# A change to a kernel

A Trainium2 kernel in raw Bass. Each change is traced through the code before it is run; then its result is given, and at the end why.

## The inputs

From the reference program:

~~~python
D_MODEL = 1024
BATCH = 1
SEQ = 256
DEPTH = 2
EPS = 1e-6
ATT_HEAD_DIM = 64
ATT_WIDTH = D_MODEL // 2
ATT_HEADS = ATT_WIDTH // ATT_HEAD_DIM
Q_BLOCK = 128
POOL_WIDTH = D_MODEL // 4
POOL_WINDOWS = (2, 4, 8, 16)
POOL_GROUPS = len(POOL_WINDOWS)
POOL_GROUP_DIM = POOL_WIDTH // POOL_GROUPS
SSM_WIDTH = D_MODEL - ATT_WIDTH - POOL_WIDTH
SSM_GROUP_CH = 16
SSM_GROUPS = SSM_WIDTH // SSM_GROUP_CH
SSM_STATE = 64
IN_COLS = 3 * ATT_WIDTH + ATT_HEADS + POOL_WIDTH + SSM_WIDTH
IN_SPLITS = (ATT_WIDTH, 2 * ATT_WIDTH, 3 * ATT_WIDTH, 3 * ATT_WIDTH + ATT_HEADS,
             3 * ATT_WIDTH + ATT_HEADS + POOL_WIDTH)
PEER_HEADS = 8
PEER_KEYS = 128
PEER_EXPERTS = PEER_KEYS * PEER_KEYS
PEER_QDIM = 256
PEER_HALF = PEER_QDIM // 2
PEER_TOPK = 16
PEER_CHUNK = 128
kernel_name = 'hybrid_fox_pool_s5_peer'
_drawn_inputs = setup_inputs
def setup_inputs(seed: int = 0) -> dict:
    key = jax.random.key(seed)
    ks = jax.random.split(key, 26)
    L, D = DEPTH, D_MODEL
    f32 = jnp.float32
    def nrm(k, shape, scale):
        return jax.random.normal(k, shape, f32) * scale
    def gain(k, shape):
        return 1.0 + 0.05 * jax.random.normal(k, shape, f32)
    n_idx = jnp.arange(SSM_STATE, dtype=f32)
    return {
        'x': nrm(ks[0], (BATCH, SEQ, D), 1.0),
        'norm1_g': gain(ks[1], (L, D)),
        'w_in': nrm(ks[2], (L, D, IN_COLS), D ** -0.5),
        'f_bias': jax.random.uniform(ks[3], (L, ATT_HEADS), f32, 1.0, 5.0),
        'q_gain': gain(ks[4], (L, ATT_HEAD_DIM)),
        'k_gain': gain(ks[5], (L, ATT_HEAD_DIM)),
        'pool_w': nrm(ks[6], (L, POOL_GROUPS, POOL_GROUP_DIM, POOL_GROUP_DIM), POOL_GROUP_DIM ** -0.5),
        'pool_scale': gain(ks[7], (L, POOL_WIDTH)),
        'ssm_a_re': -0.5 + 0.01 * jax.random.normal(ks[8], (L, SSM_GROUPS, SSM_STATE), f32),
        'ssm_a_im': math.pi * n_idx + 0.01 * jax.random.normal(ks[9], (L, SSM_GROUPS, SSM_STATE), f32),
        'ssm_log_dt': jax.random.uniform(ks[10], (L, SSM_GROUPS), f32, math.log(1e-3), math.log(1e-1)),
        'ssm_b_re': nrm(ks[11], (L, SSM_GROUPS, SSM_STATE, SSM_GROUP_CH), (2 * SSM_GROUP_CH) ** -0.5),
        'ssm_b_im': nrm(ks[12], (L, SSM_GROUPS, SSM_STATE, SSM_GROUP_CH), (2 * SSM_GROUP_CH) ** -0.5),
        'ssm_c_re': nrm(ks[13], (L, SSM_GROUPS, SSM_GROUP_CH, SSM_STATE), 0.5),
        'ssm_c_im': nrm(ks[14], (L, SSM_GROUPS, SSM_GROUP_CH, SSM_STATE), 0.5),
        'ssm_d': gain(ks[15], (L, SSM_WIDTH)),
        'glu_w': nrm(ks[16], (L, SSM_WIDTH, SSM_WIDTH), SSM_WIDTH ** -0.5),
        'glu_b': nrm(ks[17], (L, SSM_WIDTH), 0.01),
        'out_norm_g': gain(ks[18], (L, D)),
        'w_out': nrm(ks[19], (L, D, D), D ** -0.5),
        'norm2_g': gain(ks[20], (L, D)),
        'peer_wq': nrm(ks[21], (L, D, PEER_HEADS * PEER_QDIM), D ** -0.5),
        'peer_keys': nrm(ks[22], (L, PEER_HEADS, 2, PEER_KEYS, PEER_HALF), PEER_HALF ** -0.5),
        'peer_u': nrm(ks[23], (L, PEER_EXPERTS, D), D ** -0.5),
        'peer_v': nrm(ks[24], (L, PEER_EXPERTS, D), PEER_HEADS ** -0.5),
    }
def setup_inputs(seed=0):
    import zlib
    import numpy as np
    out = dict(_drawn_inputs(seed))
    spreads = {}
    factors = {'ssm_a_re': 6.416, 'glu_b': 5.617}
    for name, (base, spread) in spreads.items():
        noise = np.random.default_rng([zlib.crc32(name.encode()), seed]).standard_normal(out[name].shape)
        drawn = base * np.exp(spread * noise) if base else spread * noise
        out[name] = __import__('jax').numpy.asarray(drawn.astype(out[name].dtype))
    for name, factor in factors.items():
        out[name] = (out[name] * factor).astype(out[name].dtype)
    return out
~~~

## The kernel

This version passes the check below. Parts that the changes do not touch are left out, as marked.

~~~python
from contextlib import ExitStack
import numpy as np
import concourse.bass as bass
from concourse import mybir
F32 = mybir.dt.float32
BF16 = mybir.dt.bfloat16
U32 = mybir.dt.uint32
ALU = mybir.AluOpType
ACT = mybir.ActivationFunctionType
AX = mybir.AxisListType
P = 128
D = 1024
KD = D // P
HALF = P // 2
SEQ = 256
TILES = SEQ // P
DEPTH = 2
STEPS = DEPTH * TILES
EPS = 1e-6
HEADS, DH = 8, 64
PAIRS = HEADS // 2
WINDOWS = (2, 4, 8, 16)
GROUPS, STATE, GCH = 16, 64, 16
SB = GROUPS * STATE // P
BCH = 2 * GCH
PH, KEYS, TOPK = 8, 128, 16
# ... lines 27 to 33 stand in the diff
WARM = 4
NEG = -2.0 ** 100
REPLACED = -3.0e38
HALVINGS = 9
TERMS = 5
GELU_C, GELU_S = 0.044715, 0.7978845608028654
CONST = {}
_at = 0
for _name, _w in (("ident", P), ("mask", P), ("ones", P), ("band", 4 * P), ("prev", 64), ("first", 64),
                  ("iota", 2 * TOPK), ("minus", HEADS), ("fold", HALF)):
    CONST[_name] = (_at, _at + _w)
    _at += _w
CONST_W = _at
SMALL = {}
_at = 0
for _name, _w in (("g1", 8), ("fbias", 1), ("qg", 1), ("kg", 1), ("pscale", 2), ("dskip", 2), ("glub", 2), ("og", 8),
                  ("gluw", 512), ("poolw", 256), ("cre", SB * BCH), ("cim", SB * BCH), ("g2c", 8), ("g2", D)):
    SMALL[_name] = (_at, _at + _w)
    _at += _w
SMALL_W = _at
SMALL_FIRST, SMALL_REST = SMALL["fbias"][1], SMALL["g2c"][1]
LSB = DEPTH * SB
FACTORS = ("are", "aim", "ldt")
CHUNKS = 20
CH_SSM, CH_POOL, CH_Q, CH_K, CH_V, CH_OUT, CH_ROUTE = 0, 1, 2, 4, 6, 8, 12
CHUNK_W = KD * 256 + 256
POOL_W = 256 + HEADS
MIX = (("normA",), ("normT",), ("u", "uT", "mul0"), ("p", "up", "f", "fx", "ln", "mul1"), ("cum", "bu", "cm", "mul2"),
# ... lines 62 to 69 stand in the diff
        "mixp", "mul3", "sq1", "scan1", "scan2", "scan3", "scan4", "scan5", "scan6", "logits0", "scan7", "big0", "logits1",
        "scan8", "big1", "qkv5", "v", "turnback0", "even0", "turnback1", "even1", "turn0", "oua2", "turn1", "pv0", "pv1",
        "merge1", "out2", "turnback2", "turnback3", "turnback4", "attg", "sq0", "turnback5", "fold", "oua0", "merge0",
        "x1p", "y", "z", "out0", "glu", "sq2", "out1", "x1a", "merge2", ("normA", 1), "out3", "x1", "h2T", "h2",
        "route0", ("xT", 1), ("hTe", 1), "rp1", ("u", 1), "soft0", ("uT", 1), ("p", 1), ("up", 1), ("qkv0", 1),
# ... lines 75 to 110 stand in the diff
def chunk_order():
    first = {"u": CH_SSM, "p": CH_POOL, "qkv": CH_Q, "out": CH_OUT, "route": CH_ROUTE}
    order = []
    for kind, a, b in ORDER:
        name = a.rstrip("0123456789") if kind == "mix" else ""
        if name in first:
            order.append((b, first[name] + int(a[len(name):] or 0)))
    return order
USES = chunk_order()
RING = [c for c in USES if not in_slot(*c)]
FREE = CH_POOL
PLACES = (8, 9, 10, 11, FREE, 0, SLOTS - 1, 2, 3, 4, 5, 6, 7)
def place(E):
    return PLACES[E % SLOTS]
def held(i):
    return SLOTS - 1 if i == CH_POOL else i
def width(i):
    return CHUNK_W if i >= CH_ROUTE else KD * POOL_W if i == CH_POOL else KD * 256
def uses(n, i):
# ... lines 130 to 141 stand in the diff
    return sec_order(sec) if n == 0 else 3 + n
def sec_order(sec):
    return (2, 1, 3)[sec]
def trunk(nc, x, consts, small, factors, drives, weights, experts0, experts1, out):
    ctx = ExitStack()
    with ctx:
        experts = (experts0, experts1)
        def sb(name, shape, dt=F32):
            return ctx.enter_context(nc.sbuf_tensor(name, shape, dt))
        def sem(name):
            return ctx.enter_context(nc.semaphore(name))
        cst = sb("cst", [P, CONST_W])
        sml = sb("sml", [P, SMALL_W])
        tabc = sb("tabc", [P, len(FACTORS), LSB])
        ring = sb("ring", [P, 2, CHUNK_W])
        slots = sb("slots", [P, SLOTS * 2 * D + KD * HEADS])
        slot = slots[:, 0:SLOTS * 2 * D].rearrange("p (a b) -> p a b", a=SLOTS)
        xs = sb("xs", [P, TILES, D])
        h2 = sb("h2", [P, 2, D])
        hT = sb("hT", [P, KD, P])
        W = [sb(f"work{i}", [P, D]) for i in range(4)]
        rot = sb("rot", [P, 2, SB, P])
        carry = sb("carry", [P, 2, SB])
        step = sb("step", [P, LSB])
        inv = sb("inv", [P, 2, LSB])
        zz = sb("zz", [P, 2, 2, LSB])
        uu = sb("uu", [P, 2, 2, LSB])
        ta = sb("ta", [P, 2, 2, LSB])
# ... lines 170 to 267 left out
        idx = sb("idx", [P, 2, PICKS], U32)
        gate = sb("gate", [P, 2, PICKS])
        ge = sb("ge", [P, 3, 2, GRP])
# ... lines 271 to 274 left out
        names = ["cst_in", "x_in0", "x_in1", "small_in0", "small_in1", "rest_in0", "rest_in1", "ring_in0", "ring_in1", "chunk_used", "ident_in", "g2_in0", "g2_in1", "eps_set", "mask_ready", "ft_ready", "mul_ready", "c_bar_ready",
                 "att_ready", "poolg_ready", "x1p_ready", "x1a_ready", "sg_ready", "r0_ready", "first_sc", "first_routed", "zeroed", "h2T_late", "blank", "cm_set", "cm_ready", "prep_ready", "qT_ready", "x1_psum", "factors_in", "tab_in", "inverse_ready", "dt_ready", "coef_ready", "rot_ready", "sumsq_x", "rms_x", "xn_ready", "rx_ready", "xn1_ready", "xT_psum", "hT_ready", "hT1_ready", "f_psum",
                 "uT_ready", "fx_ready", "up_ready", "ln_ready", "c_ready",
                 "bu_psum", "rot_in_done", "states_ready", "carry_ready", "y_psum", "yd_ready", "z_ready",
# ... lines 279 to 283 left out
                 "h2T_ready", "qT_psum", "qTs_ready", "sc_ready", "parts_ready", "top_ready", "gexp_ready", "gated", "routed",
                 "dots_ready", "gelu_ready", "w_ready", "diag_ready", "expert_done", "drained",
                 "out_written", "dve_chain", "act_chain", "pool_chain"]
        S = {name: sem(name) for name in names}
        chunk_in = [sem(f"chunk_in{i}") for i in range(CH_ROUTE)]
        landed = [sem(f"slot_in{i}") for i in range(SLOTS)]
        def c_(name, rows=P):
            a, b = CONST[name]
            return cst[0:rows, a:b]
        def s_(name, rows=P):
            a, b = SMALL[name]
            return sml[0:rows, a:b]
# ... lines 296 to 300 left out
        def run(pieces, opened, closed):
            for kind, a, b in ORDER:
                name = a.rstrip("0123456789") if kind == "mix" else ""
                if kind == "open":
                    opened(a, b)
                elif kind == "close":
                    closed(a, b)
                elif a in pieces:
                    pieces[a](b)
                elif name in pieces:
                    pieces[name](b, int(a[len(name):]))
# ... lines 312 to 329 left out
        def _(sp):
            def chunk(i):
                at = held(i) * 2 * D
                sp.dma_start(slots[:, at:at + width(i)], weights[0, i, :, 0:width(i)]).then_inc(chunk_in[i], 16)
            def small_(l):
                sp.dma_start(sml[:, 0:SMALL_FIRST], small[l, :, 0:SMALL_FIRST]).then_inc(S[f"small_in{l}"], 16)
            def rest_(l):
                cols = slice(SMALL_FIRST, SMALL_REST)
                sp.dma_start(sml[:, cols], small[l, :, cols]).then_inc(S[f"rest_in{l}"], 16)
            def g2_(l):
                sp.dma_start(sml[:, SMALL_REST:], small[l, :, SMALL_REST:]).then_inc(S[f"g2_in{l}"], 16)
            def drive_(l):
                sp.dma_start(bT[:, :, :, :].rearrange("p a b c -> p (a b c)"), drives[l]).then_inc(S["tab_in"], 16)
            sp.dma_start(tabc[:, :, :], factors).then_inc(S["factors_in"], 16)
            sp.dma_start(xs[:, 0, :], x[0]).then_inc(S["x_in0"], 16)
            sp.dma_start(cst[:, 0:P], consts[:, 0:P]).then_inc(S["ident_in"], 16)
            small_(0)
            chunk(CH_SSM)
            chunk(CH_POOL)
            chunk(CH_Q)
            sp.dma_start(cst[:, P:], consts[:, P:]).then_inc(S["cst_in"], 16)
            drive_(0)
            rest_(0)
            for i in range(1, 6):
                chunk(CH_Q + i)
            sp.dma_start(xs[:, 1, :], x[1]).then_inc(S["x_in1"], 16)
            for i in (2, 0, 1, 3):
                chunk(CH_OUT + i)
# ... lines 358 to 364 stand in the diff
                    sp.wait_ge(S["bu_psum"], TILES)
                    drive_(1)
                if c == 1:
                    sp.wait_ge(S["s_ready"], 1)
                    sp.wait_ge(S["chunk_used"], uses(0, CH_OUT + 2))
                if c >= 2:
                    sp.wait_ge(S["chunk_used"], uses(*RING[c - 2]))
                w = width(i)
                sp.dma_start(ring[:, c % 2, 0:w], weights[n // TILES, i, :, 0:w]).then_inc(S[f"ring_in{c % 2}"], 16)
            for n in range(2, STEPS):
                for half in range(2):
                    cols = slice(half * 512, half * 512 + 512)
                    sp.wait_ge(S["drained"], 2 * n + half + 1)
                    sp.dma_start(out[n - 2, :, cols], xs[:, n % 2, cols]).then_inc(S["out_written"], 16)
            sp.wait_ge(S["out_written"], 64)
        @block.gpsimd
        def _(pool):
            chain = [0]
            def link(ins):
                chain[0] += 1
                ins.then_inc(S["pool_chain"], 1)
                pool.wait_ge(S["pool_chain"], chain[0])
            def lag(ins):
                chain[0] += 1
                ins.then_inc(S["pool_chain"], 1)
                if chain[0] > 1:
                    pool.wait_ge(S["pool_chain"], chain[0] - 1)
            def tt(o, a, b, op):
# ... lines 393 to 399 left out
            pool.wait_ge(S["zeroed"], 1)
            link(pool.memset(cM[:, :, :], 0.0))
            pool.wait_ge(S["ident_in"], 16)
            pool.wait_ge(S["cst_in"], 16)
            pool.tensor_copy(cM[0:HEADS, :, :], c_("minus", HEADS).unsqueeze(2).to_broadcast([HEADS, HEADS, P])
                             ).then_inc(S["cm_set"], 1)
            pool.tensor_copy(identb[:, :], ident)
            pool.tensor_copy(maskb[:, :], c_("mask")).then_inc(S["mask_ready"], 1)
            def gather(n, quad):
                src = experts[n // TILES]
                for E in experts_of(n, quad):
                    e = E - PICKS * n
                    if E == 0:
                        pool.wait_ge(S["first_routed"], 1)
                    elif e % TOPK == 0 or E == TOPK // 2:
                        pool.wait_ge(S["routed"], PH * n + e // TOPK + 1)
                    if E < SLOTS:
                        if place(E) == FREE:
                            pool.wait_ge(S["xT_psum"], 4)
                        for i in range(CH_ROUTE):
                            if held(i) == place(E):
                                pool.wait_ge(S["chunk_used"], max(uses(0, i), uses(1, i) if in_slot(1, i) else 0))
                    else:
                        pool.wait_ge(S["expert_done"], by_tensor(E - SLOTS + 1))
                    pool.indirect_dma_start(
                        out=slot[:, place(E), :], out_offset=None, in_=src,
                        in_offset=bass.IndirectOffsetOnAxis(ap=idx[:, n % 2, e:e + 1], axis=0),
                    ).then_inc(landed[place(E)], 16)
# ... lines 428 to 434 stand in the diff
            run(dict(tab=tab), gather, lambda n, quad: None)
        @block.scalar
        def _(act):
            chain = [0]
            def link(ins):
                chain[0] += 1
                ins.then_inc(S["act_chain"], 1)
                act.wait_ge(S["act_chain"], chain[0])
            counts = {}
            def told(ins, name, by=1):
                counts[name] = counts.get(name, 0) + by
                ins.then_inc(S[name], by)
                act.wait_ge(S[name], counts[name])
            def root(o, x, bias):
                return act.activation(o, x, ACT.Sqrt, bias=bias)
            def rms(n, ready, count, col, sumsq, done, scratch):
                act.wait_ge(S[ready], count)
                told(act.activation(scratch, xs[:, n % 2, :], ACT.Square, scale=D ** -0.5,
                               accum_out=st[:, col:col + 1]), sumsq)
                if n == 0:
# ... lines 455 to 462 stand in the diff
                    told(act.activation(slot[:, FREE, 0:D], xs[:, 1, :], ACT.Copy, scale=st[:, 7:8]), "xn1_ready")
                elif n == 0:
                    act.preload_act_table_set("sqrt_and_others")
                    rms(0, "x_in0", 16, 0, "sumsq_x", "rms_x", W[1][:, :])
                    act.preload_act_table_set("natural_log_exp_and_others")
                else:
                    rms(n, "drained", 2 * (n - 1), 0, "sumsq_x", "rms_x", W[1][:, :])
            def hTe(n):
                act.wait_ge(S["xT_psum"], 2 * n + 2)
                act.wait_ge(S["c_bar_ready"], 1)
                for k in range(KD):
                    ins = act.activation(hT1[:, k, :], xT_at(n)[:, k // 4, (k % 4) * P:(k % 4) * P + P], ACT.Copy,
                                         scale=s_("g1")[:, k:k + 1])
                    if k % 4 == 3:
                        told(ins, "hT1_ready")
            def uT_(n):
                act.wait_ge(S["chunk_used"], uses(n, CH_SSM))
                told(act.copy(uT[:, n % 2, :, :].rearrange("p a b -> p (a b)"), u_at(n)), "uT_ready")
            def prep(n):
                act.wait_ge(S["rest_in0"], 16)
                act.activation(ogq[:, 2:4], s_("og")[:, 6:8], ACT.Copy, scale=0.5)
                for i in range(2):
                    act.activation(ogq[:, i:i + 1], s_("og")[:, 4 + i:5 + i], ACT.Copy, scale=s_("pscale")[:, i:i + 1])
                act.activation(psq[:, :], s_("pscale"), ACT.Copy, scale=1 / 16)
                act.activation(qgs[:, :], s_("qg"), ACT.Copy, scale=DH ** -0.5)
                told(act.activation(hglub[:, :], s_("glub"), ACT.Copy, scale=0.5), "prep_ready")
            def cm(n):
                t = n % TILES
# ... lines 491 to 500 left out
            def dt(n):
                act.wait_ge(S["factors_in"], 16)
                act.preload_act_table_set("natural_log_exp_and_others")
                told(act.activation(step[:, :], tabc[:, 2, :], ACT.Exp), "dt_ready")
# ... lines 505 to 523 left out
            def mul(n, part):
# ... lines 525 to 532 left out
                for b in range(SB):
                    at = l * SB + 2 * (b % 4) + b // 4
                    cols = slice(b * BCH, b * BCH + BCH)
                    ins = act.activation(to[:, cols], src[:, cols], ACT.Copy, scale=drive_c[:, r, at:at + 1])
# ... lines 537 to 544 left out
            def glu(n):
# ... lines 546 to 553 left out
            def qkn(n, part=0):
# ... lines 555 to 557 left out
                if n >= 2:
                    act.wait_ge(S["y_psum"], n + 1)
# ... lines 560 to 567 left out
            def qkT(n):
# ... lines 569 to 577 left out
            def logits(n, a):
                act.wait_ge(S["nmax_ready"], 4 * a + 4)
                for i in range(4):
                    at = 4 * a + i
                    told(act.activation(W[2][:, at * P:at * P + P], PX[:, a, i * P:i * P + P], ACT.Exp,
                                        bias=att_s[:, 0, at:at + 1], accum_out=att_s[:, 1, at:at + 1]), "exp_ready")
            def turn(n, a):
# ... lines 585 to 593 left out
            def att(n, i):
# ... lines 595 to 598 left out
                for h in (2 * i, 2 * i + 1):
                    if h < HEADS:
                        H = HEADS * n + h
                        act.wait_ge(S["nmax_ready"], H + 1)
                        if H >= 2:
                            act.wait_ge(S["probT_psum"], H - 1)
                        told(act.activation(prob[:, h % 2, 0:w], PX[:, h % 2, 0:w], ACT.Exp,
                                            bias=att_s[:, 0, h:h + 1], accum_out=att_s[:, 1, h:h + 1]), "exp_ready")
            def pool_(n):
                act.wait_ge(S["pool_psum"], n + 1)
                if n == TILES:
                    act.wait_ge(S["c_bar_ready"], 2)
                told(act.copy(h2[:, n % 2, 512:768], PB[:, 3, 0:256]), "pool_ready")
            def sq_sec(n, sec):
                if sec == 0:
                    act.wait_ge(S["att_ready"], n + 1)
                    return act.activation(sq_at(n, 0), PB[:, 2, :], ACT.Square, scale=(HEADS * DH) ** -0.5)
                if sec == 1:
                    act.wait_ge(S["mix_psum"], n + 1)
                    for pr in range(2):
                        ins = act.activation(merged(n, 4 + pr), PB[:, 3, 256 + pr * P:256 + pr * P + P], ACT.Copy,
                                             scale=ogq[:, pr:pr + 1])
                    told(ins, "poolg_ready")
                    for pr in range(2):
                        ins = act.activation(sq_at(n, 1)[:, pr * P:pr * P + P], PB[:, 3, 256 + pr * P:256 + pr * P + P],
                                             ACT.Square, scale=psq[:, pr:pr + 1])
                    return ins
                act.wait_ge(S["s_ready"], n + 1)
# ... lines 627 to 632 stand in the diff
                else:
                    told(sq_sec(n, sec), "sq_ready")
            def merge(n, sec=None):
                if sec == 1:
                    act.preload_act_table_set("sqrt_and_others")
                act.wait_ge(S["norm_psum"], normed(n, 2 if sec is None else sec))
                told(root(rn[:, :] if sec is None else rn[:, sec:sec + 1], norm_at(n, sec), eps), "norm_rms")
                if sec == 0:
                    act.preload_act_table_set("gelu_apprx_tanh_and_others")
            def x1_(n):
                if n:
                    rms(n, "x1_ready", 2 * n + 2, 2, "sumsq_x1", "rms_x1", W[1][:, :])
                    return
                square(0)
                link(act.activation(st[:, 6:7], st[:, 4:5], ACT.Identity, bias=eps))
            def square(half):
                c = slice(half * 512, half * 512 + 512)
                act.wait_ge(S["x1_ready"], half + 1)
                link(act.activation(W[1][:, c], xs[:, 0, c], ACT.Square, scale=D ** -0.5,
                                    accum_out=st[:, 4 + half:5 + half]))
            def h2_(n):
                square(1)
                told(root(st[:, 3:4], st[:, 5:6], st[:, 6:7]), "rms_x1")
            def h2T(n):
                if n == 0:
                    act.wait_ge(S["h2T_psum"], 1)
                    for k in range(4):
                        ins = act.activation(hT[:, k, :], PB[:, 0, k * P:k * P + P], ACT.Copy, scale=s_("g2c")[:, k:k + 1])
# ... lines 661 to 666 left out
            def rp(n, h=0):
                R = PH * n + h
                act.wait_ge(S["qT_psum"], q_by(R))
                if R >= 2:
                    act.wait_ge(S["chunk_used"], uses((R - 2) // PH, CH_ROUTE + (R - 2) % PH))
# ... lines 672 to 683 left out
            def route(n, h):
                R = PH * n + h
# ... lines 686 to 689 left out
                if R >= 2:
                    act.wait_ge(S["routed"], R - 1)
# ... lines 692 to 695 left out
                if h + 1 < PH:
                    rp(n, h + 1)
            def soft(n, h):
                R = PH * n + h
# ... lines 700 to 703 left out
            def weigh(n, quad):
                G = QUADS * n + quad
                act.wait_ge(S["dots_ready"], G + 1)
                told(act.activation(ge[:, 1, G % 2, :], ge[:, 0, G % 2, :], ACT.Gelu_apprx_tanh), "gelu_ready")
                mine = experts_of(n, quad)
                if quad % PER_HEAD == 0 and quad < QUADS:
                    act.wait_ge(S["gated"], PH * n + quad // PER_HEAD + 1)
                for i, E in enumerate(mine):
                    e = E - PICKS * n
# ... lines 713 to 726 left out
            run(dict(uT=uT_act, mul=mul, h2=h2_, dt=dt, normA=normA, hTe=hTe, prep=prep, cm=cm, up=up_, fx=fx, qkT=qkT, ln=ln, z=z, glu=glu, qkn=qkn, v=v, att=att, pool=pool_, sq=sq,
                     logits=logits, turn=turn,
                     merge=merge, x1=x1_, h2T=h2T, rp=rp, route=route, soft=soft), lambda n, quad: None, weigh)
        @block.vector
        def _(dve):
# ... lines 732 to 761 left out
            def power(n, part):
                if part == 0:
                    dve.wait_ge(S["zeroed"], 1)
                    dve.wait_ge(S["dt_ready"], 1)
                    lag(stt(zz[:, 0, 0, :], tabc[:, 0, :], 0.5 ** HALVINGS, step[:, :], ALU.mult, ALU.mult))
                    link(stt(zz[:, 1, 1, :], tabc[:, 1, :], 0.5 ** HALVINGS, step[:, :], ALU.mult, ALU.mult))
# ... lines 768 to 775 left out
                elif part < 4:
# ... lines 777 to 799 left out
            def rotate_(n, part):
# ... lines 801 to 803 left out
                if part == 2:
                    told(dve.tensor_copy(done_[:, :], phase[:, 0, 0:SB]), "rot_ready")
# ... lines 806 to 814 left out
            def normT(n):
# ... lines 816 to 844 left out
            def bu(n):
                dve.wait_ge(S["rot_ready"], n // TILES + 1)
# ... lines 847 to 855 left out
            def scan(n, part=9):
# ... lines 857 to 862 left out
                for r, b in todo if part == 9 else todo[2 * part - 2:2 * part] if part else ():
                    x = W[r][:, b * P:b * P + P]
                    at = n // TILES * SB + b
                    ins = dve.tensor_tensor_scan(x, decay[:, at:at + 1].to_broadcast([P, P]), x,
# ... lines 867 to 869 left out
            def turnback(n, part):
# ... lines 871 to 873 left out
                elif part == 1:
                    link(tt(spare, w3[1], sin_, ALU.mult))
                elif part == 2:
                    link(tt(w3[3], w3[3], spare, ALU.subtract))
                elif part == 3:
                    link(tt(w3[1], w3[1], cos_, ALU.mult))
                elif part == 4:
                    link(tt(w3[0], w3[0], sin_, ALU.mult))
                else:
                    told(tt(w3[1], w3[1], w3[0], ALU.add), "states_ready")
                    link(dve.tensor_copy(carry[:, 0, :], w3[3][:, :, P - 1]))
                    told(dve.tensor_copy(carry[:, 1, :], w3[1][:, :, P - 1]), "carry_ready")
            def fold(n):
# ... lines 887 to 890 left out
                if l:
                    dve.wait_ge(S["y_psum"], TILES)
# ... lines 893 to 902 left out
            def y_(n):
                dve.wait_ge(S["y_psum"], n + 1)
# ... lines 905 to 909 left out
            def glu(n):
# ... lines 911 to 917 left out
            def qkn(n, part=2):
# ... lines 919 to 929 left out
            def qkT(n):
# ... lines 931 to 963 left out
            def attg(n):
# ... lines 965 to 968 left out
            def add_section(n, sec, told_as):
# ... lines 970 to 974 left out
                x1 = xs[:, n % 2, :]
                told(stt(x1, out_at(n, i).rearrange("p a b -> p (a b)"), rn[:, sec:sec + 1], x1, ALU.mult, ALU.add),
                     told_as, 2 if sec == 2 else 1)
            def x1p(n):
                add_section(n, 1, "x1p_ready")
            def x1a(n):
# ... lines 981 to 984 left out
            def x1_(n):
                x1 = xs[:, n % 2, :]
                if n == 0:
                    dve.wait_ge(S["norm_rms"], sec_order(2))
                    link(dve.reciprocal(rn[:, 2:3], rn[:, 2:3]))
                    for half in range(2):
# ... lines 991 to 995 left out
                        told(stt(x1[:, c], acc[:, half, :], rn[:, 2:3], x1[:, c], ALU.mult, ALU.add), "x1_ready")
# ... lines 997 to 1013 left out
            def h2T(n):
# ... lines 1015 to 1020 left out
            def top16(pairs, found=None):
                step = lag if len(pairs) == 2 else link
                for vals, inds, src, scratch in pairs:
                    step(dve.max(vals[:, 0:8], src))
                for vals, inds, src, scratch in pairs:
                    step(dve.match_replace(scratch, vals[:, 0:8], src, REPLACED))
                for vals, inds, src, scratch in pairs:
# ... lines 1028 to 1030 left out
                    else:
                        step(ins)
# ... lines 1033 to 1040 left out
            def route_first(n):
# ... lines 1042 to 1044 left out
                rows = ts[:, 0, :].unsqueeze(2).to_broadcast([P, TOPK, TOPK])
                cols = ts[:, 1, :].unsqueeze(1).to_broadcast([P, TOPK, TOPK])
                link(tt(cand[:, 0, :].rearrange("p (a b) -> p a b", a=TOPK), rows, cols, ALU.add))
                dve.wait_ge(S["parts_ready"], 1)
                for half in range(2):
# ... lines 1050 to 1062 left out
                    at = c_("iota").rearrange("p (i a) -> p i a", i=2).unsqueeze(2).to_broadcast(eight)
                    link(tt(hot, bj[:, 1:3, o].unsqueeze(3).to_broadcast(eight), at, ALU.is_equal))
                    link(tt(hot, hot, ti[:, :, :].unsqueeze(2).to_broadcast(eight), ALU.mult))
                    link(dve.tensor_reduce(ex[:, 0:2, o], hot, AX.X, ALU.add))
                    told(stt(idx[:, 0, o], ex[:, 0, o], float(KEYS), ex[:, 1, o], ALU.mult, ALU.add),
                         ("first_routed", "routed")[half])
            def weights_of(n, h):
                dve.wait_ge(S["gexp_ready"], PH * n + h + 1)
# ... lines 1071 to 1073 left out
            def route(n, h):
                R = PH * n + h
# ... lines 1076 to 1083 left out
                rows = lambda a: a.unsqueeze(2).to_broadcast([P, TOPK, TOPK])
                cols = lambda a: a.unsqueeze(1).to_broadcast([P, TOPK, TOPK])
                link(tt(c3(0), rows(ts[:, 0, :]), cols(ts[:, 1, :]), ALU.add))
# ... lines 1087 to 1095 left out
                told(dve.scalar_tensor_tensor(idx[:, n % 2, h * TOPK:(h + 1) * TOPK], ex[:, 0, :], float(KEYS),
                                              ex[:, 1, :], ALU.mult, ALU.add), "routed")
                weights_of(n, h)
            def drain(n):
                dve.wait_ge(S["expert_done"], by_tensor(PICKS * (n + 1)))
                if n == STEPS - 1:
                    dve.wait_ge(S["w_ready"], G_LAST + 1)
                for half in range(2):
                    for i in range(2):
                        rows, cols = slice(HALF * i, HALF * i + HALF), slice(half * 512, half * 512 + 512)
                        x_part = xs[rows, n % 2, cols]
                        sums = acc[HALF * half:HALF * half + HALF, i, :]
                        if n == STEPS - 1:
                            E = PICKS * STEPS - 1
                            ins = stt(x_part, slot[rows, place(E), D + half * 512:D + half * 512 + 512],
                                      ge[rows, 2, G_LAST % 2, 0:1], sums, ALU.mult, ALU.add)
# ... lines 1112 to 1114 left out
            def ge_(i, n, quad):
                return ge[:, i, (QUADS * n + quad) % 2, 0:len(experts_of(n, quad))]
            def dots(n, quad):
                mine = experts_of(n, quad)
                d = ge_(0, n, quad)
                if QUADS * n + quad >= 2:
                    dve.wait_ge(S["gelu_ready"], QUADS * n + quad - 1)
# ... lines 1122 to 1126 left out
            run(dict(scan_im=scan_im, inverse=inverse, fold=fold, attg=attg, x1p=x1p, x1a=x1a, h2=h2_, power=power, rotate=rotate_, normA=normA, normT=normT, uT=u_out, cum=cum,
                     warm=blank, h2T=h2T, turnback=turnback, bu=bu, scan=scan, backA=back, backB=back_im, y=y_, glu=glu, qkn=qkn, qkT=qkT,
                     big=big, even=even, max=biggest, nrm=norm_pair, x1=x1_, route=route,
                     drain=drain), dots, lambda n, quad: None)
        @block.tensor
        def _(pe):
            def chunk(n, i):
                if in_slot(n, i):
                    pe.wait_ge(chunk_in[i], 16)
                    at = held(i) * 2 * D
                    return slots[:, at:at + width(i)]
# ... lines 1138 to 1144 left out
            def normT(n):
# ... lines 1146 to 1169 left out
            def p_(n):
# ... lines 1171 to 1176 left out
            def f_(n):
                pe.wait_ge(S["ft_ready"], n + 1)
                pe.transpose(f_at(n), ftok[:, :], ident).then_inc(S["f_psum"], 1)
            def bu(n):
                pe.wait_ge(S["uT_ready"], n + 1)
                pe.wait_ge(S["tab_in"], 16 * (n // TILES + 1))
                if n:
                    pe.wait_ge(S["sc_ready"], PH * n + 1)
# ... lines 1185 to 1190 left out
                for hf in range(2):
                    for r in range(2):
                        for j in range(4):
                            rows = slice(BCH * j, BCH * j + BCH)
                            ins = pe.matmul(bu_at(n)[:, j, (2 * hf + r) * P:(2 * hf + r + 1) * P], bT[rows, hf, r, :],
                                            uT[rows, n % 2, hf, :], start=True, stop=True)
                ins.then_inc(S["bu_psum"], 1)
            def qkv(n, i):
# ... lines 1199 to 1211 left out
            def y_(n):
                pe.wait_ge(S["states_ready"], n + 1)
# ... lines 1214 to 1223 left out
                ins.then_inc(S["y_psum"], 1)
            def glu(n):
# ... lines 1226 to 1232 left out
            def qkT(n):
# ... lines 1234 to 1242 left out
            def logits(n, h):
# ... lines 1244 to 1254 left out
            def one_head(n, h, o, w):
                t = n % TILES
                rows = slice(DH * (h % 2), DH * (h % 2) + DH)
                pe.matmul(o, qT[rows, t, h // 2, :], kT[rows, h // 2, 0:w], start=True, stop=False)
# ... lines 1259 to 1261 left out
            def pre(n, a):
# ... lines 1263 to 1269 left out
            def logits0(n, a):
                pe.wait_ge(S["qT_ready"], 2)
                for i in range(4):
                    rows = slice(DH * a, DH * a + DH)
                    ins = pe.matmul(PX[:, a, i * P:i * P + P], qT[rows, 0, i, :], kT[rows, i, 0:P], start=False,
                                    stop=(i == 3))
                ins.then_inc(S["logits_psum"], 4)
            def turn0(n, a):
                pe.wait_ge(S["prob_ready"], 4 * a + 4)
                for i in range(4):
                    at = 4 * a + i
                    ins = pe.transpose(PB[:, a, i * P:i * P + P], W[2][:, at * P:at * P + P], ident)
                ins.then_inc(S["probT_psum"], 4)
            def pv0(n, a):
# ... lines 1284 to 1286 left out
                for i in range(4):
                    h, at = 2 * i + a, 4 * a + i
                    ins = pe.matmul(PB[DH * a:DH * a + DH, 2, i * P:i * P + P], V[:, 0, h * DH:(h + 1) * DH],
                                    W[2][:, at * P:at * P + P], start=True, stop=True)
                ins.then_inc(S["pv_psum"], 4)
            def turn(n, h):
# ... lines 1293 to 1301 left out
            def pv(n, h):
# ... lines 1303 to 1312 left out
            def att(n, i):
                before = [h for h in (2 * i - 2, 2 * i - 1) if h >= 0]
                for h in before:
                    turn(n, h)
                for h in (2 * i, 2 * i + 1):
                    if h < HEADS:
                        logits(n, h)
                for h in before:
                    pv(n, h)
            def pool_(n):
# ... lines 1323 to 1336 left out
            def mixp(n):
# ... lines 1338 to 1344 left out
            def merge(n, sec=None):
                pe.wait_ge(S["sq_ready"], normed(n, 2 if sec is None else sec))
                for i in range(3) if sec is None else (sec,):
                    sq = sq_at(n, i)
                    for k, of in enumerate(BLOCKS[i]):
                        ins = pe.matmul(norm_at(n, i), sq[:, k * P:k * P + P], ones[:, 0:1], start=(k == 0), stop=(of == BLOCKS[i][-1]))
                ins.then_inc(S["norm_psum"], 1)
            def out_(n, i, steps):
                c = chunk(n, CH_OUT + i)
                first, last = (0, 3) if i < 2 else (2 * i, 2 * i + 1)
                for k, half in steps:
                    ins = pe.matmul(out_at(n, i)[:, half, :], merged(n, k),
                                    c[:, (k % 2) * D + half * 512:(k % 2) * D + half * 512 + 512],
                                    start=(k == first), stop=(k == last))
# ... lines 1359 to 1363 left out
            def out_a(n, i):
# ... lines 1365 to 1368 left out
                elif i == 3:
                    pe.wait_ge(S["sg_ready"], n + 1)
                    pe.wait_ge(S["x1a_ready" if n else "x1p_ready"], n + 1)
                elif i == 0:
                    pe.wait_ge(S["att_ready"], n + 1)
                return out_(n, i, both_halves(2 * i))
            def out_b(n, i):
# ... lines 1376 to 1380 left out
                if n or i == 1:
                    out_a(n, i)
                used(out_(n, i, both_halves(2 * i + 1)))
            def h2T(n):
# ... lines 1385 to 1391 left out
            def rp(n, h=0):
                R = PH * n + h
# ... lines 1394 to 1424 left out
            def route(n, h):
# ... lines 1426 to 1428 left out
                pe.wait_ge(S["qTs_ready"], q_by(PH * n + h))
# ... lines 1430 to 1434 left out
                if h + 1 < PH:
                    rp(n, h + 1)
            def warm(n):
                pe.wait_ge(S["blank"], 1)
                for i in range(WARM):
                    pe.matmul(PB[:, 3, :], W[2][:, 0:P], W[2][:, 0:512], start=True, stop=True)
            waiting = []
            def add_last():
                if not waiting:
                    return
                n, quad = waiting.pop()
                if quad == 0 and n:
                    pe.wait_ge(S["drained"], 2 * n)
                if quad == 0 and n == STEPS - 1:
                    pe.wait_ge(S["x1_ready"], 2 * STEPS)
                    for i in range(2):
                        rows = slice(HALF * i, HALF * i + HALF)
                        for half in range(2):
                            pe.matmul(acc[HALF * half:HALF * half + HALF, i, :], c_("fold")[rows, :],
                                      xs[rows, n % 2, half * 512:half * 512 + 512], start=True, stop=False,
                                      skip_group_check=True)
                for E in experts_of(n, quad):
                    if E in BY_VECTOR:
                        continue
                    d = by_tensor(E)
                    pe.wait_ge(S["diag_ready"], d + 1)
                    for i in range(2):
                        rows = slice(HALF * i, HALF * i + HALF)
                        for half in range(2):
                            ins = pe.matmul(acc[HALF * half:HALF * half + HALF, i, :], diag[rows, d % DIAGS, :],
                                            slot[rows, place(E), D + half * 512:D + half * 512 + 512],
# ... lines 1466 to 1477 stand in the diff
    c = np.zeros((P, CONST_W), np.float32)
    def put(name, a):
        c[:, CONST[name][0]:CONST[name][1]] = a
    s, t = np.arange(P)[:, None], np.arange(P)[None, :]
    put("ident", np.eye(P))
    put("mask", np.where(t <= s, 0.0, NEG))
    put("ones", 1.0)
    band, prev, first = np.zeros((P, 4, P)), np.zeros((P, 4, 16)), np.zeros((P, 4, 16))
    for g, w in enumerate(WINDOWS):
        inside = (s <= t) & (s > t - w)
        band[:, g] = inside / w - (s == t)
        prev[:, g] = ((s - P > t - w) / w)[:, :16]
        first[:, g] = (inside / np.minimum(t + 1, w) - inside / w)[:, :16]
    put("band", band.reshape(P, -1))
    put("prev", prev.reshape(P, -1))
    put("first", first.reshape(P, -1))
    put("iota", np.concatenate([np.arange(TOPK) * TOPK, np.arange(TOPK)])[None, :])
    put("minus", -np.eye(P, HEADS))
    put("fold", np.concatenate([np.eye(HALF)] * 2))
    return c
def small_pack(i):
    L = DEPTH
    o = np.zeros((L, P, SMALL_W), np.float32)
    drive = np.zeros((L, P, 2, 2, P), np.float32)
    factors = np.zeros((P, len(FACTORS), L, SB), np.float32)
    def put(name, a):
        c0, c1 = SMALL[name]
        o[:, :a.shape[1], c0:c1] = a
# ... lines 1506 to 1535 left out
def weight_pack(i):
# ... lines 1537 to 1551 left out
    for h in range(PH):
# ... lines 1553 to 1555 left out
def kernel(**inputs):
# ... lines 1557 to 1559 left out
    rows = [np.concatenate([i["peer_u"][l], i["peer_v"][l]], 1) for l in range(DEPTH)]
    small, factors, drives = small_pack(i)
    arrays = {
# ... lines 1563 to 1568 left out
        "experts0": rows[0],
        "experts1": rows[1],
# ... lines 1571 to 1577 left out
~~~

## The check

Each version is built for the chip and then run in the instruction-level simulator with its race detector on. The run must end, and the outputs must be finite and agree with the reference within bounds. A version can fail by a data race, a semaphore race, a deadlock, NaN or inf, wrong values, a read of memory that it has not written, or a refusal by the build. The simulator fills memory that was never written with NaN and refuses most reads of bytes that still belong to an earlier tile. The race detector takes semaphore waits and drains, with what follows from them, as order. Queue order serves between TensorE's matmuls and transposes, except in the row-tile case below; on another engine it does not order a compute instruction's write after an earlier compute instruction's read, whatever the distance. It also counts as data races, when nothing orders them, two engines on one PSUM bank and 32-partition quadrant, reads included; two matmuls from different row tiles of one tiling mode into one bank and quadrant; and two Pool instructions in which different Q7 cores both read or both write the same 16 partitions, the cores being counted from each operand's start partition. A wait on an engine's compute instruction covers its earlier compute instructions. Most reads of SBUF or PSUM bytes last written under another tensor's name are refused, padding included.

## Change 1, to the kernel above

~~~diff
--- before.py
+++ after.py
@@ -27,7 +27,7 @@
 EXPERTS = KEYS * KEYS
 PICKS = PH * TOPK
 SLOTS = 13
-GRP = 2
+GRP = 4
 QUADS = PICKS // GRP
 PER_HEAD = TOPK // GRP
 DIAGS = 6
@@ -62,8 +62,7 @@
        ("qkv0", "scan", "mul3"), ("qkv1", "backA"), ("qkv2", "fold", "backB"), ("y", "z", "qkv3"),
        ("glu", "qkv4", "qkn"), ("qkv5",), ("qkT", "v"), ("att0", "max0", "nrm0", "pool"),
        ("att1", "max1", "nrm1", "mixp"), ("att2", "max2", "nrm2"), ("att3", "max3", "nrm3"),
-       ("att4", "attg", "sq"), ("merge", "out0"), ("out1", "x1a"), ("out2", "x1p"), ("out3", "x1"), ("h2T", "rp"),
-       ("route0",))
+       ("att4", "attg", "sq"), ("merge", "out0"), ("out1", "x1a"), ("out2", "x1p"), ("out3", "x1"), ("h2T", "rp"))
 MIX0 = ("warm", "dt", "power0", "normA", "power1", "normT", "inverse", "power2", "u", "uT", "p", "up", "power3",
         "power4", "qkv0", "f", "prep", "fx", "ln", "mul0", "rotate0", "rotate1", "cum", "cm", "mul1", "mul2",
         "qkv1", "rotate2", "bu", "qkv2", "qkv3", "qkn0", "scan0", "qkn1", "scan_im", "qkv4", "pool", "qkT", "pre0", "pre1",
@@ -75,36 +74,36 @@
         ("f", 1), ("fx", 1), ("ln", 1), ("qkv1", 1), "route1", "soft1", ("cum", 1), ("cm", 1), ("qkv2", 1), ("qkv3", 1),
         ("qkv4", 1), ("qkv5", 1))
 MIX1 = (("bu",), ("scan",), ("backA",), ("backB",), ("y", "z"), ("glu", "pool"),
-        ("att0", "max0", "nrm0"), ("att1", "max1", "nrm1", "mixp"), ("att2", "max2", "nrm2"),
+        ("att0", "max0", "nrm0", "tab5"), ("att1", "max1", "nrm1", "mixp", "tab6"), ("att2", "max2", "nrm2", "tab7"),
         ("att3", "max3", "nrm3"), ("att4", "attg", "sq"), ("merge", "out0"), ("out1", "x1a"),
-        ("out2", "x1p"), ("out3", "x1"), ("h2T", "rp"), ("route0",), ("route1",),
-        ("route2",), ("route3", "tab5"), ("route4", "tab6"), ("route5", "tab7"), ("route6",), ("route7",))
-ROUTES = tuple((f"route{h}",) for h in range(1, PH))
-FOLLOWS = {"normT", "u", "qkv0", "y", "glu", "qkT", "att1", "att2", "att3", "att4", "out0", "h2T"}
+        ("out2", "x1p"), ("out3", "x1"), ("h2T", "rp"))
+ROUTES = tuple((f"route{h}",) for h in range(PH))
+EMPTY = (0, ())
+def rows_of(n):
+    if n == 0:
+        rows = [(1, r) for r in ((), ("qkn",), ("qkT", "v"))] + [(0, r) for r in ROUTES[2:]] + [(1, r) for r in MIX1]
+    elif n < STEPS - 1:
+        m = n + 1
+        rows = [EMPTY, (m, MIX[0]), (n, ROUTES[6]), (m, MIX[1]), (n, ROUTES[7])] + [(m, r) for r in MIX[2:]]
+    else:
+        return [EMPTY, (n, ROUTES[6]), EMPTY, (n, ROUTES[7])]
+    return rows + [(n + 1, r) for r in ROUTES[0:3]] + [EMPTY] + [(n + 1, r) for r in ROUTES[3:6]]
 def script():
     order = [("mix", s, 0) if type(s) is str else ("mix",) + s for s in MIX0]
     for n in range(STEPS):
-        if n == 0:
-            rows = [(1, r) for r in ((), ("qkn",), ("qkT", "v"))]
-            rows += [(0, r) for r in ROUTES[1:]] + [(1, r) for r in MIX1]
-        else:
-            rows = [(n + 1, r) for r in MIX + ROUTES] if n + 1 < STEPS else []
-        at = 0
+        rows = rows_of(n)
         for quad in range(QUADS):
             order.append(("open", n, quad))
             if quad == 0 and n:
                 order.append(("mix", "drain", n - 1))
-            done = at
-            while at < len(rows) * (quad + 1) // QUADS:
-                step, row = rows[at]
-                if FOLLOWS.intersection(row):
-                    order.append(("mix", "adds", n))
-                order += [("mix", s, 2 if s[:3] == "tab" else step) for s in row]
-                at += 1
+            at, rest = divmod(quad * GRP, 4)
+            step, row = rows[at] if rest == 0 and at < len(rows) else EMPTY
+            order += [("mix", s, 2 if s[:3] == "tab" else step) for s in row]
             order.append(("close", n, quad))
-            for step, row in rows[done:at]:
-                order += [("mix", "soft" + s[5:], step) for s in row if s[:5] == "route"]
-    return order + [("open", n, QUADS), ("close", n, QUADS), ("mix", "drain", STEPS - 1)]
+            order += [("mix", "soft" + s[5:], step) for s in row if s[:5] == "route"]
+    for quad in (QUADS, QUADS + 1):
+        order += [("open", n, quad), ("close", n, quad)]
+    return order + [("mix", "drain", STEPS - 1)]
 ORDER = script()
 def in_slot(n, i):
     return (n == 0 and i < CH_ROUTE) or (n == 1 and i < CH_OUT)
@@ -130,12 +129,14 @@
     return USES.index((n, i)) + 1
 def experts_of(n, quad):
     start, end = PICKS * n + GRP * quad, PICKS * n + GRP * quad + GRP
-    last = PICKS * STEPS - 1
-    return range(start, min(end, last)) if start <= last else range(last, last + 1)
+    if start >= PICKS * STEPS:
+        alone = PICKS * STEPS - 2 + quad - QUADS
+        return range(alone, alone + 1)
+    return range(start, min(end, PICKS * STEPS - 2))
 BY_VECTOR = {PICKS * STEPS - 1}
 def by_tensor(E):
     return sum(1 for e in range(E) if e not in BY_VECTOR)
-G_LAST = QUADS * STEPS
+G_LAST = QUADS * STEPS + 1
 SECTION = (slice(0, 512), slice(512, 768), slice(768, 1024))
 BLOCKS = (range(0, 4), range(4, 6), range(6, 8))
 def normed(n, sec=2):
@@ -358,7 +359,7 @@
             g2_(0)
             for c, (n, i) in enumerate(RING):
                 if n == 2 and RING[c - 1][0] == 1:
-                    sp.wait_ge(S["routed"], 2 * PH)
+                    sp.wait_ge(S["routed"], PH + 1)
                     small_(1)
                     rest_(1)
                     g2_(1)
@@ -428,7 +429,8 @@
             def tab(n, part):
                 l = n // TILES
                 if part == 5:
-                    pool.wait_ge(S["states_ready"], TILES)
+                    pool.wait_ge(S["carry_ready"], TILES)
+                    pool.wait_ge(S["y_psum"], TILES)
                 rotate(l, tt, lag, link, W[1], ((1, 2, 4, 8, 16), (32,), (64,))[part - 5])
                 if part == 7:
                     pool.tensor_copy(done_[:, :], phase[:, 0, 0:SB]).then_inc(S["rot_ready"], 1)
@@ -455,8 +457,6 @@
                     act.wait_ge(S["eps_set"], 1)
                 told(root(st[:, col + 1:col + 2], st[:, col:col + 1], eps), done)
             def normA(n):
-                if n == TILES:
-                    act.wait_ge(S["rot_ready"], 2)
                 if n == 1:
                     rms(1, "x_in1", 16, 0, "sumsq_x", "rms_x", slot[:, FREE, D:2 * D])
                     act.wait_ge(S["rx_ready"], 1)
@@ -627,6 +627,8 @@
                 return act.activation(sq_at(n, 2), sT[:, :, :].rearrange("p a b -> p (a b)"), ACT.Square, scale=1 / 32)
             def sq(n, sec=None):
                 if sec is None:
+                    if n == 1:
+                        act.wait_ge(S["rot_ready"], 2)
                     link(sq_sec(n, 1))
                     link(sq_sec(n, 2))
                     told(sq_sec(n, 0), "sq_ready")
@@ -1466,12 +1468,10 @@
                                             start=(E % PICKS == 0 and n < STEPS - 1), stop=(d + 1 == by_tensor(PICKS * (n + 1))),
                                             skip_group_check=True)
                     ins.then_inc(S["expert_done"], 1)
-            def adds(n):
-                add_last()
             def close(n, quad):
                 add_last()
                 waiting.append((n, quad))
-            run(dict(adds=adds, warm=warm, pre=pre, logits=logits0, turn=turn0, pv=pv0, normT=normT, xT=normT, u=u, p=p_, f=f_, oua=out_a, bu=bu, qkv=qkv, y=y_, glu=glu, qkT=qkT, att=att, pool=pool_,
+            run(dict(warm=warm, pre=pre, logits=logits0, turn=turn0, pv=pv0, normT=normT, xT=normT, u=u, p=p_, f=f_, oua=out_a, bu=bu, qkv=qkv, y=y_, glu=glu, qkT=qkT, att=att, pool=pool_,
                      mixp=mixp, merge=merge, out=out_b, h2T=h2T, rp=rp, route=route), lambda n, quad: None, close)
             add_last()
 def const_pack():
~~~

### Trace

1. Hunks in order.
- `GRP = 4`: `QUADS` 64→32, `PER_HEAD` 8→4, `ge` [P,3,2,4].
- `MIX` loses its route0 row. `MIX1` loses its routes and gains tab5..7 in the att0..att2 rows. `ROUTES` now starts at head 0.
- `rows_of` and `script` give one row per quad. `FOLLOWS` and "adds" go.
- `experts_of` and `G_LAST` have two tail groups.
- SP loads small/rest/g2 of layer 1 after `routed` ≥ 9 (was 16).
- Pool tab5 waits `carry_ready` 2 and `y_psum` 2 (was `states_ready` 2).
- ACT: the `rot_ready` 2 wait moves from `normA(2)` to `sq(1)`.
- PE: `adds` is removed.

2. Row counts. For n=0: 3 + 6 (`ROUTES[2:]`) + 16 (`MIX1`) + 3 + 1 + 3 = 32. For n=1,2: `MIX` has 22 rows, so 5 + 20 + 7 = 32. `divmod(quad*4, 4)` gives at=quad, rest=0, so every row is emitted once. Routes 0 and 1 of n=0 stay in `MIX0`. Tile 3 gets routes 0..5 during n=2, and 6 and 7 at quads 1 and 3 of n=3. No head is lost or repeated.

3. Tail groups. (3,31): start 508, end min(512,510), so 508 and 509. (3,32): start 512, alone=510. (3,33): alone=511. Group numbers are 96+32=128 and 96+33=129=`G_LAST`. `drain` reads `ge[rows, 2, 1, 0:1]`, the parity and column of group 129. The stop flag needs d+1=511, met at E=510. `drain(3)` waits for `expert_done` 511, and exactly 511 experts go through PE. Its `w_ready` wait becomes 130, the number of groups; the increment is in left-out lines.

4. Does the short tail read unwritten bytes? `ge[:, 1, G % 2, :] <- ge[:, 0, G % 2, :]` reads four columns. Groups 0 and 1 are full, so the others hold old finite dots by group 127. The writes are ordered ahead through `dots_ready`. Harmless.

5. Slots and diags: can bigger groups lock up? At group q, Pool gathers up to E=4q+3 and waits for expert 4q-10, in group q-3. PE finishes that at close(q-2), so it lies in the past. For q=17: E=71 needs expert 58, group 14, added at close 15. If `weigh(q)` reuses one of 6 diags it needs d=4q+3-6=4q-3, in group q-1. PE adds that at close(q), after row q, and, besides SP's loads, PE row q needs only row work that ACT and DVE issue before `weigh(q)`. The diags of group q-1 already exist. No circle.

6. `weights_of` on DVE waits for `gexp_ready`, and `soft` comes after ACT's `weigh(q)`. `weigh(q)` needs `dots_ready` q+1 (issued before the DVE row) and PE's group q-1, after PE's route row. PE's route needs `qTs_ready` from earlier ACT work. `gated` at quad 8 of n=0 needs 3, and route2 is at quad 3; head 7 of n=1 is needed at quad 28, and its route is at quad 4. This closes too.

7. Drain without "adds". DVE `drain(n-1)` waits for all experts of n-1. The last group (n-1,31) is added at close(n,0). Row 0 of each n≥1 is `EMPTY`, so PE goes straight there without needing a DVE row product. PE then takes (n,0) at close(n,1) with `drained` ≥ 2n, which the drain has supplied. `normA(2)` at quad 1 of n=1 needs `drained` ≥ 2, from drain(0) at quad 0.

8. First gathers and chunks. E=0..12, except E=4 (place `FREE`, which waits for `xT_psum` ≥ 4), wait for `chunk_used` of chunks consumed in `MIX0`, including qkv5 of tile 1. At n=1 only normA and normT separate route6 from route7, and neither is in `chunk_order`. So `RING` goes ...(1,18),(1,19),(2,0), and the reload branch fires once. Ring order and PE use order are both derived from `ORDER`.

9. Early reload at `routed` ≥ 9: are layer 0 values still read? `routed` is 8 after tile 0, so 9 is route(1,0) on DVE. It comes after DVE's earlier work on tile 1 and, through route scores, after the PE and ACT work of glu, mixp and h2T(1). The printed routes take iota and keys from `cst` and the ring. The old 16 could not stay: normT(2) now precedes route7(1). The SP reaches the reload after issuing (1,19), which needs (1,17) used, at quad 31 of n=0. So layer 1 gains can arrive for normT(2).

10. tab5..7 at quads 15..17 of n=0 use `W[1]` as Pool scratch and write the rotation tables. Who still reads them? DVE's final read of `w3[1]` is the `carry` copy; `carry_ready` 2 covers it and earlier DVE work such as turnback. PE's y(1) reads the states, closed by `y_psum` 2; `states_ready` would not have sufficed here. The next printed ACT users of `W[1]` are `sq(1)` possibly (`sq_at` is left out) and `rms` in `x1_(1)`. Both follow the new wait in `sq`. `MIX1` calls "sq" with sec None, so n==1 reaches it. `normA(2)` is later on ACT's queue, and that wait has already passed, so its removed copy is covered. Whether z, y or glu of tile 1 touch `W[1]` is in left-out lines.

11. Does the `sq(1)` wait deadlock? tab7 sits behind gathers of quad 17, which need group 14 (step 5) and head 4, routed at quad 5. ACT blocks at row 19, after `weigh(18)`. PE reaches close(15) without row 19. Satisfied. `rot_ready` is 1 from rotate2 and 2 from tab7, with DVE's increment long past.

12. normT(2) between route6(1) and route7(1): is h2T still needed in `hT`? PE's route(1,6) issues `rp(n, h + 1)`, i.e. rp(1,7), before the transposes of normT(2). Matmuls complete in program order per the Trainium skill's TensorE page, so a wait on `xT_psum` covers that read. route7 itself calls no further rp. The PSUM banks of `xT_at` and of the scores, and PE's waits in normT, are left out. `bu` printing its own `sc_ready` ≥ PH*n+1 hints that normT carries no such wait, and bu(2) comes after route7(1). Whether DVE's xn of tile 2 shares space with route6's scratch is not shown either.

13. Weighing. Counts, tail groups, slot reuse and the drain handoff all close. The riskiest new access is Pool's `W[1]` scratch at tab5, closed by `pool.wait_ge(S["y_psum"], TILES)` with the `carry_ready` wait, and by the wait in `sq`. Remaining risk lies in left-out buffers and banks around normA/normT beside route6/7, where a race or deadlock would appear. The forecast is that the version passes.

Verdict before the run: it passes the check (chance of passing: 69 in 100).

### Result

The version passed the check. It also gave the right result on a Trainium2 chip.

## Why change 1 passed

A near version failed with a data race:

~~~text
RaceCondition: Single-core race (core 0)
WRITE(work1) without proper synchronization with prior op READ(work1) which is DVE instruction #511, but this WRITE is only synchronized with DVE instructions through #509.
Prior Instruction I-6555 : DVE TensorCopy wait:S[dve_chain]>=321 out=[dt.float32@carry_set+8:[[16, 128], [1, 8]]] in=[dt.float32@work1_set+127:[[1024, 128], [128, 8]]]  update:S[carry_ready]++1
Current Instruction I-539 :  PL TensorTensor wait:S[pool_chain]>=28 out=[dt.float32@work1_set:[[1024, 128], [1, 128]]] in=[dt.float32@rot_set+1024:[[2048, 128], [128, 8], [1, 16]], dt.float32@rot_set+1039:[[2048, 128], [128, 8], [0, 16]]] op=AluOpType.mult  update:S[pool_chain]++1
~~~

From that version to this one:

~~~diff
--- before.py
+++ after.py
@@ -430,4 +430,5 @@
                 l = n // TILES
                 if part == 5:
+                    pool.wait_ge(S["carry_ready"], TILES)
                     pool.wait_ge(S["y_psum"], TILES)
                 rotate(l, tt, lag, link, W[1], ((1, 2, 4, 8, 16), (32,), (64,))[part - 5])
~~~

The change moves `tab5` from late routing into the att0 row of tile 1, where Pool's `rotate(...)` takes `W[1]` (`work1`) as scratch soon after the states were built there. The most fragile point is DVE's last read of that buffer: `told(dve.tensor_copy(carry[:, 1, :], w3[1][:, :, P - 1]), "carry_ready")` stands after the add told as `states_ready`. The one wait printed in PE's `y_` is on `states_ready`, so through it `y_psum` reaches no further than that add, and two carry copies follow it; the message's #509 against #511 agrees.

The near version had only `pool.wait_ge(S["y_psum"], TILES)`. Its message shows this: I-539, a Pool write of `work1`, was ordered only through DVE #509, while I-6555, #511, reads `work1` at column 127 and updates `carry_ready`. The rule, from the message and the stated check, is that a write must be ordered after earlier reads on another engine by waits. `pool.wait_ge(S["carry_ready"], TILES)` supplies it: the second increment is that read's own completion. `y_psum` stays for PE's reads of the states.

On the far side, ACT's `act.wait_ge(S["rot_ready"], 2)` in `sq` for tile 1 stands two rows after `tab7`. It orders ACT's later printed use of `W[1]` in `x1_(1)`, and `normA(2)`, after Pool's scratch writes.

The trace in hindsight. The forecast was right. Step 10 decided it: it names the carry copy as the last read of `w3[1]` and `carry_ready` 2 as its cover, which the near version's message confirms.

Step 8 is false in "only normA and normT separate route6 from route7": in `rows_of(1)` normA precedes `ROUTES[6]`, and normT alone stands between them. Its ring order is unaffected.

Steps 9, 10 and 12 leaned on left-out lines: normT's waits, other readers of `W[1]`, the banks of `xT_at` and the scores. The result closes those doubts for the race detector, and the chip run gave right values. Step 9's claim that 16 "could not stay" is likely but not run.

To carry over. When a step that uses a shared buffer as scratch moves earlier, find the buffer's last reader on each engine, and check that a wait comes from that read, or from a later compute instruction or drain on its engine: a semaphore raised before that read, or derived from one, leaves it uncovered.
